# A change to a kernel

A Trainium2 kernel in Tile. Each change is traced through the code before it is run; then its result is given, and at the end why.

## The inputs

From the reference program:

~~~python
D_MODEL = 1024
BATCH = 1
SEQ = 512
DEPTH = 2
DEC_BATCH = 8
DEC_SEQ = 4
PAST_LEN = 256
PAGE_SIZE = 128
MIX = D_MODEL
MIX_A = MIX // 2
H_A = 4
DA = MIX_A // (2 * H_A)
DV_A = 2 * DA
MIX_B = MIX - MIX_A
H_B = 4
DB = MIX_B // H_B
HI = 8
DI = 64
TOPK_MAX = 256
QBLOCK = 128
MIX_C = MIX // 2
MIX_D = MIX - MIX_C
POOL_WINDOWS = (2, 4, 8, 16)
N_POOL_GROUPS = len(POOL_WINDOWS)
C_GROUP = MIX_C // N_POOL_GROUPS
POOL_BUF = max(POOL_WINDOWS) - 1
CHUNK = 128
D_GROUPS = 4
D_GROUP_W = MIX_D // D_GROUPS
D_FF = 4 * D_MODEL
N_EVEN = (DEPTH + 1) // 2
N_ODD = DEPTH // 2
ALPHA = (2 * DEPTH) ** 0.25
BETA = (8 * DEPTH) ** -0.25
EPS = 1e-5
E_SIZES = (2 * H_A * DA, 2 * H_A * DA, H_A * DV_A, H_B * DB, DB, DB, HI * DI, DI, HI)
E_COLS = sum(E_SIZES)
O_COLS = MIX_C + 2 * MIX_D
kernel_name = 'hybrid_diffattn_dsa_pool_sgu_step'
~~~

The reference program's inputs, by name, type and shape:

~~~text
x_prompt: float32 [1, 512, 1024]
x_sample: float32 [8, 4, 1024]
cache_a: float32 [1, 20, 128, 4, 256]
cache_b: float32 [1, 20, 128, 320]
state_pool: float32 [1, 8, 15, 512]
page_table: int32 [8, 2]
w_in_e: float32 [1, 1024, 2888]
lam_e: float32 [1, 4, 64]
subln_g: float32 [1, 128]
w_out_e: float32 [1, 1024, 1024]
w_in_o: float32 [1, 1024, 1536]
w_pool: float32 [1, 4, 128, 128]
pool_scale: float32 [1, 512]
sgu_g: float32 [1, 512]
sgu_b: float32 [1, 512]
w_s: float32 [1, 4, 128, 128]
b_s: float32 [1, 4, 128]
w_out_o: float32 [1, 1024, 1024]
w_mlp1: float32 [2, 1024, 4096]
w_mlp2: float32 [2, 4096, 1024]
ln_g: float32 [2, 2, 1024]
ln_b: float32 [2, 2, 1024]
~~~

## The kernel

This version passes the check below. Parts that the changes do not touch are left out, as marked.

~~~python
import math
from contextlib import ExitStack
import numpy as np
import concourse.bass as bass
import concourse.tile as tile
from concourse import mybir
from concourse._compat import with_exitstack
F32 = mybir.dt.float32
F32R = mybir.dt.float32r
I32 = mybir.dt.int32
AF = mybir.ActivationFunctionType
OP = mybir.AluOpType
AX = mybir.AxisListType
PSUM = bass.MemoryType.PSUM
NEG = -1.0e30
SENT = -3.0e38
BIG = 3.0e38
ALPHA = 4.0 ** 0.25
EPS = 1e-5
LAM_INIT = 0.8 - 0.6 * math.exp(0.0)
TH = (256, 288)
WIN = (2, 4, 8, 16)
SK, SV, SKB, SVB, SKI, SQ, SQB, SQI = 0, 4, 8, 9, 10, 11, 15, 19
WIDE = (1, 2, 4, 5, 6)
# ... lines 25 to 27 left out
def bcast_rows(ap, n):
    return bass.AP(tensor=ap.tensor, offset=ap.offset, ap=[[0, 128], [1, n]])
@with_exitstack
def step(ctx: ExitStack, tc, I, O):
    nc = tc.nc
    V, A, G, PE, SP = nc.vector, nc.scalar, nc.gpsimd, nc.tensor, nc.sync
    consts = ctx.enter_context(tc.tile_pool(name="consts", bufs=1))
    acts = ctx.enter_context(tc.tile_pool(name="acts", bufs=2))
    wp = ctx.enter_context(tc.tile_pool(name="wp", bufs=1))
    psum = ctx.enter_context(tc.tile_pool(name="psum", bufs=1, space=PSUM))
    def pmm():
        p = psum.tile([128, 512], F32, name="mm", bufs=3)
        return p
    def ps_s():
        p = psum.tile([128, 512], F32, name="s", bufs=2)
        return p
    def ps_t():
        p = psum.tile([128, 512], F32, name="t", bufs=2)
        return p
    def ps_o():
        p = psum.tile([128, 512], F32, name="o", bufs=1)
        return p
    NW = 3
    state = {"n": 0, "wide": None, "lo": "G"}
    later = []
    def flush():
        while later:
            later.pop(0)()
    def piece(src, cols=128, parts=1, dma=None):
        raw = wp.tile([128, 8, 128], F32, name="wraw", bufs=2)
# ... lines 58 to 66 left out
        hi = pool.tile([128, 8, 128], F32R, name="whi", bufs=nb)
        lo = pool.tile([128, 8, 128], F32R, name="wlo", bufs=nb)
        e = {"G": G, "V": V}[state["lo"][n % len(state["lo"])]]
        for i in range(parts):
            k = slice(8 // parts * i, 8 // parts * (i + 1))
            (dma or SP).dma_start(raw[:, k, :cols], src[:, k])
            A.activation(hi[:, k], raw[:, k], AF.Copy)
            e.tensor_sub(lo[:, k], raw[:, k], hi[:, k].bitcast(F32))
# ... lines 75 to 78 left out
    def proj(w, x, nk=8, w0=0, x0=0, pivot=None):
        wh, wl = w
        xh, xl = x
        p = pmm()
        o = p[:, :xh.shape[2]]
        for k in range(nk):
            PE.matmul(o, wh[:, w0 + k], xh[:, x0 + k], start=k == 0, stop=False)
            PE.matmul(o, wh[:, w0 + k], xl[:, x0 + k], start=False, stop=False)
            PE.matmul(o, wl[:, w0 + k], xh[:, x0 + k], start=False, stop=k == nk - 1 and pivot is None)
        if pivot is not None:
            PE.matmul(o, pivw, pivot, start=False, stop=True)
        return o
    def act_pair(name, hf):
        h = acts.tile([128, 8, TH[hf]], F32R, name=f"{name}h{hf}", bufs=1)
        l = acts.tile([128, 8, TH[hf]], F32R, name=f"{name}l{hf}", bufs=1)
        return h, l
    jp = consts.tile([128, 128], I32)
    G.iota(jp, pattern=[[1, 128]], base=0, channel_multiplier=-1)
    ident = consts.tile([128, 128], F32)
    V.tensor_scalar(ident, jp, 0.0, None, op0=OP.is_equal)
    ones = consts.tile([128, 128], F32)
    V.memset(ones, 1.0 / 1024.0)
    ones1 = consts.tile([128, 128], F32)
    V.memset(ones1, 1.0)
    pivw = consts.tile([128, 128], F32R)
    A.activation(pivw, ones1, AF.Copy, scale=-1.0 / 128.0)
    epsc = consts.tile([128, 1], F32)
    V.memset(epsc, EPS)
    mhalf = consts.tile([128, 4], F32)
    V.memset(mhalf, -0.5)
    lng = consts.tile([128, 2, 2, 8], F32)
    lnb = consts.tile([128, 2, 2, 8], F32)
    lnba = consts.tile([128, 2, 2, 8], F32)
    def ln_consts():
        SP.dma_start(lng, I["ln_g"])
        SP.dma_start(lnb, I["ln_b"])
        G.tensor_scalar(lnba, lnb, ALPHA, None, op0=OP.mult)
    X = [None, None]
    OA = [None, None]
    p1 = None
    Z = []
    def lnt(name, hf, bufs=1):
        t = (p1 if name != "rl" else state["wide"][0]).tile([128, TH[hf]], F32, name=f"{name}{hf}", bufs=bufs)
        return t
    class Norm:
        def __init__(self, hf, l, i, ps=None):
            self.hf, self.l, self.i = hf, l, i
            self.ps = ps
            self.zh = self.acc = self.q = None
            self.n = 0
        def add(self, m, w, x, **part):
# ... lines 130 to 133 left out
            if self.zh is None:
                self.zh = p1.tile([128, n], F32R, name=f"zh{hf}")
                A.activation(self.zh, z, AF.Copy)
                pv = (self.ps or ps_o)()[:, :n]
                PE.matmul(pv, pivw, self.zh, start=True, stop=True)
                V.tensor_add(z, z, pv)
            self.n += 1
            if self.n == 1:
# ... lines 142 to 144 left out
                return
            e = G if self.i == 0 and self.n < 7 else V
            last = self.acc
            if self.n == 2:
# ... lines 149 to 153 left out
            if self.n == 5:
                A.activation(p1.tile([128, 1], F32, name="warm"), sq[:, 0:1], AF.Sqrt)
        def finish(self, out=None, between=()):
# ... lines 157 to 162 left out
            if 4 * l + 2 * i + hf in WIDE:
                ms, qs = ((self.ps or p)()[:, :n] for p in (ps_t, ps_s))
                PE.matmul(ms, ones, self.acc, start=True, stop=True)
                PE.matmul(qs, ones, self.q, start=True, stop=True)
                mb, t, rb = lnt("mu", hf), lnt("q", hf), lnt("acc", hf)
                A.activation(t, ms, AF.Square)
# ... lines 169 to 176 left out
            else:
                blocks = [0, 128] + [160] * hf
                nb = len(blocks)
                st = (self.ps or ps_s)()
                for b, t0 in enumerate(blocks):
                    PE.matmul(st[:, b:b + 1], self.acc[:, t0:t0 + 128], ones[:, 0:1], start=True, stop=True)
                    PE.matmul(st[:, 3 + b:4 + b], self.q[:, t0:t0 + 128], ones[:, 0:1], start=True, stop=True)
                sb = p1.tile([128, 4, 3], F32, name=f"st{hf}")
                mu, q, r, t = (sb[:, j, :nb] for j in range(4))
# ... lines 186 to 194 left out
                def spread(v, ps, e):
                    o = ps()[:, :n]
                    for b, t0 in enumerate(blocks):
                        d = p1.tile([128, 128], F32, name="dg", bufs=3)
                        if e is A:
                            A.activation(d, ident, AF.Copy, scale=v[:, b:b + 1])
                        else:
                            e.tensor_scalar(d, ident, v[:, b:b + 1], None, op0=OP.mult)
                        if b < 2:
                            PE.matmul(o[:, t0:t0 + 128], ones1, d, start=True, stop=True)
                        else:
                            PE.matmul(o[:, 256:], ones1, d[:, 96:], start=True, stop=True)
                    return o
                mb = lnt("mu", hf)
                A.activation(mb, spread(mu, self.ps or ps_t, A), AF.Copy)
                rb = spread(r, self.ps or ps_s, V)
            if out is None:
                X[hf] = act_pair("xa", hf)
                xh, xl = X[hf]
            for m in range(8):
                g, b = lng[:, l, i, m:m + 1], lnb[:, l, i, m:m + 1]
                zm = z[:, m]
                (G if m % 2 else V).tensor_sub(zm, zm, mb)
                V.scalar_tensor_tensor(zm, zm, g, rb, op0=OP.mult, op1=OP.mult)
                if out is None:
                    A.activation(xh[:, m], zm, AF.Identity, bias=b)
                    V.scalar_tensor_tensor(xl[:, m], zm, b, xh[:, m].bitcast(F32), op0=OP.add, op1=OP.subtract)
                    A.activation(zm, zm, AF.Identity, bias=lnba[:, l, i, m:m + 1], scale=ALPHA)
                else:
                    A.activation(zm, zm, AF.Identity, bias=b)
                    if m % 2 or m == 6:
                        a = m - (m < 6)
                        SP.dma_start(out[:, a:m + 1], z[:, a:m + 1])
# ... lines 228 to 232 left out
    pk = ck.enter_context(tc.tile_pool(name="pk", bufs=1))
    with ExitStack() as c0:
        ce = c0.enter_context(ExitStack())
        pe = ce.enter_context(tc.tile_pool(name="pe", bufs=1, side="right"))
        p0 = c0.enter_context(tc.tile_pool(name="p0", bufs=1))
        NE = 9
        NS = 3
        def etile():
            e = p0.tile([128, 512], F32, name="e", bufs=NE)
            return e
        state["lo"] = "V"
        W0 = piece(I["w_kiw"], 72, dma=A)
        for hf in range(2):
            X[hf] = act_pair("xa", hf)
            n = 1 if hf else 2
            for k in range(0, 8, n):
                raw = etile()[:, :n * TH[hf]].rearrange("p (a b) -> p a b", a=n)
                (A if hf else SP).dma_start(raw, I[f"x{hf}"][:, k:k + n])
                A.activation(X[hf][0][:, k:k + n], raw, AF.Copy)
                V.tensor_sub(X[hf][1][:, k:k + n], raw, X[hf][0][:, k:k + n].bitcast(F32))
        later.append(ln_consts)
        tri = p0.tile([128, 512], F32)
        V.memset(tri[:, :384], 0.0)
        V.tensor_scalar(tri[:, 384:], jp, 0.0, NEG, op0=OP.is_gt, op1=OP.mult)
        pt_i = pe.tile([128, 16], I32)
        SP.dma_start(pt_i, bcast_rows(I["page_table"], 16))
        pt_f = pe.tile([128, 16], F32)
        V.tensor_copy(pt_f, pt_i)
        prow = pe.tile([128, 1], F32)
        G.iota(prow, pattern=[[0, 1]], base=0, channel_multiplier=1, allow_small_or_imprecise_dtypes=True)
        rows = pk.tile([128, 16], I32)
        V.tensor_scalar(rows, pt_f, 128.0, prow, op0=OP.mult, op1=OP.add)
        rows64 = pe.tile([128, 8], I32)
        for g in range(2):
            r_ = slice(64 * g, 64 * g + 64)
            V.tensor_scalar(rows64[r_], pt_f[r_, g::2], 64.0, prow[0:64], op0=OP.mult, op1=OP.add)
        def gather(out, src, i, r=rows):
            G.indirect_dma_start(out=out, out_offset=None, in_=src,
                                 in_offset=bass.IndirectOffsetOnAxis(ap=r[:, i:i + 1], axis=0))
        kx = pe.tile([128, 8, 128], F32)
        def g_kx(s):
            later.append(lambda: gather(kx[:, s], I["cache_i"], s, rows64))
        for s in range(8):
            g_kx(s)
        kvb = pe.tile([128, 8, 2, 256], F32)
        def g_kvb(i):
            later.append(lambda: gather(kvb[:, i // 2, i % 2], I["cache_b"], i))
        for i in range(16):
            g_kvb(i)
        lamr = pe.tile([128, 4, 64], F32)
        SP.dma_start(lamr.rearrange("p a b -> p (a b)"), bcast_rows(I["lam"], 256))
        lscr = pe.tile([128, 64], F32)
        ldot = pe.tile([128, 2], F32)
# ... lines 286 to 289 left out
        nlam = pk.tile([128, 1], F32)
        V.tensor_sub(nlam, ldot[:, 1:2], ldot[:, 0:1])
        V.tensor_scalar(nlam, nlam, -LAM_INIT, None, op0=OP.add)
        g08 = pk.tile([128, 1], F32)
        SP.dma_start(g08, I["subln_g"])
        V.tensor_scalar(g08, g08, 1.0 - LAM_INIT, None, op0=OP.mult)
        S = pk.tile([128, 23, 32], F32)
        wsrc = I["w_in_e"]
        cnt = {"w": 0, "ev": 0}
        def copy_out(out, in_):
            cnt["ev"] += 1
            if cnt["ev"] % 2:
                A.activation(out, in_, AF.Copy)
            else:
                V.tensor_copy(out, in_)
        def eproj(slot, name="e", bufs=NE):
            w = piece(wsrc[cnt["w"]])
            cnt["w"] += 1
            e = p0.tile([128, 512], F32, name=name, bufs=bufs)
            for hf in range(2):
                p = proj(w, X[hf])
                A.activation(e[:, 256 * hf:256 * hf + 256], p[:, :256], AF.Copy)
                if hf:
                    V.tensor_copy(S[:, slot], p[:, 256:])
            return e
        def vproj(slot):
            return eproj(slot, "v", 2)
        def stack_tile():
            t = p0.tile([128, 2, 512], F32R, name="st", bufs=NS)
            return t
        LOW, HIGH = slice(0, 64), slice(64, 128)
        KI = etile()
        KK = pe.tile([128, 2, 512], F32R)
        for hf in range(2):
            p = proj(W0, X[hf])
            c = slice(256 * hf, 256 * hf + 256)
            A.activation(KK[LOW, 0, c], p[LOW, :256], AF.Copy)
            A.activation(KK[HIGH, 0, c], p[LOW, :256], AF.Copy)
# ... lines 328 to 333 left out
        wn = pe.tile([128, 4, 8], F32)
        work = {}
        for qi in (3, 2, 1):
            pt = ps_t()
            PE.transpose(pt[:, :128], KI[:, 128 * qi:128 * qi + 128], ident)
            V.tensor_scalar(wn[:, qi], pt[:, 64:72], float(np.float32(8 ** -0.5)) * 0.125, None, op0=OP.mult)
            work[qi] = pe.tile([128, 128 * (qi + 1)], F32, name=f"wk{qi}")
        def index_scores(qi, c, U):
            L = 128 * (qi + 1)
            wk = work[qi]
            for par in range(2):
                h = 2 * c + par
                s = ps_s()
                for i in range(2):
                    PE.matmul(s[:, :L], U[:, par, 128 * qi:128 * qi + 128], KK[:, i, :L], start=i == 0, stop=i == 1)
                r = p0.tile([128, 512], F32, name="relu", bufs=2)
                A.activation(r[:, :L], s[:, :L], AF.Relu)
                V.scalar_tensor_tensor(wk, r[:, :L], wn[:, qi, h:h + 1], tri[:, 512 - L:] if h == 0 else wk,
                                       op0=OP.mult, op1=OP.add)
        def stacked(U, p, c):
            for par, (own_, other) in enumerate(((LOW, HIGH), (HIGH, LOW))):
                A.activation(U[own_, par, c], p[own_, :256], AF.Copy)
                V.tensor_sub(U[other, par, c], p[own_, :256], U[own_, par, c].bitcast(F32))
        def topk(wk, rounds):
            n = wk.shape[0]
            for _ in range(rounds):
                m8 = pe.tile([128, 8], F32, name="m8", bufs=4)
                V.max(m8[:n], wk)
                V.match_replace(wk, m8[:n], wk, SENT)
            V.tensor_scalar(wk, wk, SENT, NEG, op0=OP.not_equal, op1=OP.mult)
        for c in range(4):
            w = piece(wsrc[cnt["w"]])
            cnt["w"] += 1
            U = stack_tile()
            for hf in range(2):
                p = proj(w, X[hf])
                stacked(U, p, slice(256 * hf, 256 * hf + 256))
                if hf:
                    V.tensor_copy(S[:, SQI + c], p[:, 256:])
            for qi in (3, 2, 1):
                index_scores(qi, c, U)
        state["lo"] = "G"
        m32 = pe.tile([32, 8, 4], F32)
# ... lines 377 to 381 left out
        erep = pe.tile([32, 4, 32], F32)
        V.tensor_copy(erep, ident[:32, None, :32].to_broadcast([32, 4, 32]))
        erepb = pe.tile([32, 8, 4, 4], F32)
# ... lines 385 to 388 left out
        smask = pk.tile([128, 288], F32)
        V.memset(smask[:, :256], 0.0)
        pt = ps_t()
        PE.matmul(pt[:, :32], erepf, m32f, start=True, stop=True)
        V.tensor_copy(smask[:, 256:], pt[:, :32])
        selmb = pe.tile([128, 288], F32)
        def sample_index():
            qis = pe.tile([128, 8, 8, 4], F32)
# ... lines 397 to 401 left out
            pt = ps_t()
            PE.transpose(pt[:32, :128], S[:, SKI], ident)
            wns = pe.tile([32, 8], F32)
            V.tensor_scalar(wns, pt[:32, 64:72], float(np.float32(8 ** -0.5)) * 0.125, None, op0=OP.mult)
            selt = pe.tile([32, 8, 8, 4], F32)
            V.tensor_copy(selt, ident[:32, :32].rearrange("p (s t) -> p s t", t=4)[:, :, None, :]
                          .to_broadcast([32, 8, 8, 4]))
            V.tensor_mul(selt, selt, wns[:, None, :, None].to_broadcast([32, 8, 8, 4]))
            sel = pe.tile([128, 2, 32], F32)
            for st in range(2):
                pt = ps_t()
                PE.transpose(pt[:, :32], selt[:, 4 * st:4 * st + 4].rearrange("p s h t -> p (s h t)"),
                             ident[:32, :32])
                V.tensor_copy(sel[:, st], pt[:, :32])
            rs = []
            for st in range(2):
                d = [ps_s(), ps_s()]
                for s4 in range(4):
                    s = 4 * st + s4
                    for g in range(2):
                        PE.matmul(d[g][32 * s4:32 * s4 + 32, :128],
                                  qis[64 * g:64 * g + 64, s].rearrange("p h t -> p (h t)"),
                                  kx[64 * g:64 * g + 64, s], start=True, stop=True)
                PE.matmul(d[0][:, 128:160], qis[0:64, 4 * st:4 * st + 4].rearrange("p s h t -> p (s h t)"),
                          S[0:64, SKI], start=True, stop=True)
                r = p0.tile([128, 512], F32, name="relu", bufs=2)
                A.activation(r[:, 0:128], d[0][:, :128], AF.Relu)
                A.activation(r[:, 256:288], d[0][:, 128:160], AF.Relu)
                A.activation(r[:, 128:256], d[1][:, :128], AF.Relu)
                rs.append(r)
            sc = ps_t()
            for st in range(2):
                PE.matmul(sc[:32, :288], sel[:, st], rs[st][:, :288], start=st == 0, stop=st == 1)
            wks = pe.tile([32, 296], F32)
            V.memset(wks[:, 288:], SENT)
            V.memset(wks[:, 288:295], BIG)
            V.tensor_copy(wks[:, :256], sc[:32, :256])
            V.tensor_add(wks[:, 256:288], sc[:32, 256:288], m32f)
            return wks
        def sample_select(wks):
            topk(wks[:, :295], 9)
            pt = ps_t()
            PE.matmul(pt[:, :288], erepb.rearrange("p a b c -> p (a b c)"), wks[:, :288], start=True, stop=True)
            A.activation(selmb, pt[:, :288], AF.Copy)
        def soft(s, L, mask, scale, name, sums, pool=p0):
            sm = pool.tile([128, 512 if pool is p0 else 288], F32, name=name, bufs=2 if pool is p0 else 1)
            nb = pool.tile([128, 1], F32, name="nb", bufs=4)
            V.tensor_tensor_reduce(out=sm[:, :L], in0=s, in1=mask, scale=-scale, scalar=BIG,
                                   op0=OP.add, op1=OP.min, accum_out=nb)
            A.activation(sm[:, :L], sm[:, :L], AF.Exp, bias=nb, scale=-1.0, accum_out=sums)
            return sm
        def rms_rows(o, r1, n, w, pool=p0):
            on = pool.tile([128, n, 128], F32, name="on" + w, bufs=1)
            V.tensor_mul(on, o, r1[:, :, None].to_broadcast([128, n, 128]))
            sq = pool.tile([128, n, 128], F32, name="relu", bufs=2)
            A.activation(sq, on, AF.Square)
            ss = pool.tile([128, n], F32, name="ss" + w)
            V.tensor_reduce(ss, sq, axis=AX.X, op=OP.add)
            V.tensor_scalar(ss, ss, 1.0 / 128.0, EPS, op0=OP.mult, op1=OP.add)
            G.tensor_tensor(ss, ss, mhalf[:, :n], op=OP.pow)
            V.tensor_mul(on, on, ss[:, :, None].to_broadcast([128, n, 128]))
            return on
        for hf in range(2):
            OA[hf] = act_pair("ha", hf)
        def split_to(hf, ktile, cols, src, scale=None):
            oh, ol = OA[hf]
            c0_, c1_ = cols
            hi, lo = oh[:, ktile, c0_:c1_], ol[:, ktile, c0_:c1_]
            if scale is not None:
                A.activation(hi, src, AF.Copy, scale=scale)
                V.scalar_tensor_tensor(lo, src, scale, hi.bitcast(F32), op0=OP.mult, op1=OP.subtract)
            else:
                A.activation(hi, src, AF.Copy)
                V.tensor_sub(lo, src, hi.bitcast(F32))
        def diff_head(h):
            q = eproj(SQ + h)
            k = eproj(SK + h)
            v = vproj(SV + h)
            SP.dma_start(O["a_p"][h, 0], k)
            SP.dma_start(O["a_p"][h, 1], v)
            return q, k, v
        VN = {}
        def diff_values(h):
            pt = ps_t()
            for j in range(4):
                PE.transpose(pt[:, 128 * j:128 * j + 128], QKV[h][2][:, 128 * j:128 * j + 128], ident)
            VN[h] = p0.tile([128, 4, 128], F32, name="vn", bufs=2)
            A.activation(VN[h].rearrange("p a b -> p (a b)"), pt, AF.Copy)
        def diff_attn(h, qis):
            q, k, _ = QKV[h]
            n = len(qis)
            sums = p0.tile([128, 2, 4], F32, name="sums", bufs=2)
            o = ps_o()
            for i, qi in enumerate(qis):
                L = 128 * (qi + 1)
                e = []
                s2 = None
                for m in range(2):
                    if L > 256 or m == 0:
                        s2 = ps_s()
                    s = s2[:, 256:] if L <= 256 and m else s2
                    PE.matmul(s[:, :L], q[64 * m:64 * m + 64, 128 * qi:128 * qi + 128], k[64 * m:64 * m + 64, :L],
                              start=True, stop=True)
                    e.append(soft(s[:, :L], L, tri[:, 512 - L:], 0.125, f"sm{m}", sums[:, m, i:i + 1]))
                c = p0.tile([128, 1], F32, name="c", bufs=2)
                V.reciprocal(c, sums[:, 1, i:i + 1])
                V.scalar_tensor_tensor(c, c, nlam, sums[:, 0, i:i + 1], op0=OP.mult, op1=OP.mult)
                V.scalar_tensor_tensor(e[0][:, :L], e[1][:, :L], c, e[0][:, :L], op0=OP.mult, op1=OP.add)
                pt = ps_t()
                for j in range(qi + 1):
                    PE.transpose(pt[:, 128 * j:128 * j + 128], e[0][:, 128 * j:128 * j + 128], ident)
                at = p0.tile([128, 512], F32, name="at", bufs=2)
                copy_out(at[:, :L], pt[:, :L])
                for j in range(qi + 1):
                    PE.matmul(o[:, 128 * i:128 * i + 128], at[:, 128 * j:128 * j + 128], VN[h][:, j],
                              start=j == 0, stop=j == qi)
            r1 = p0.tile([128, 4], F32, name="r1", bufs=2)
            V.reciprocal(r1[:, :n], sums[:, 0, :n])
            on = rms_rows(o[:, :128 * n].rearrange("p (a b) -> p a b", a=n), r1[:, :n], n, "")
            pt = ps_t()
            for i in range(n):
                PE.transpose(pt[:, 128 * i:128 * i + 128], on[:, i], ident)
            for i in range(0, n, 2):
                split_to(qis[i] // 2, h, (0, 256), pt[:, 128 * i:128 * i + 256], g08)
        def sparse_block(qi, QB, KB, vbn):
            L = 128 * (qi + 1)
            mask = tri[:, 384:] if qi == 0 else work[qi]
            o = ps_o()
            for h in range(4):
                s = ps_s()
                PE.matmul(s[:, :L], QB[h][:, 128 * qi:128 * qi + 128], KB[:, :L], start=True, stop=True)
                su = p0.tile([128, 1], F32, name="su", bufs=2)
                e = soft(s[:, :L], L, mask, float(np.float32(128 ** -0.5)), f"sm{h % 2}", su)
                V.reciprocal(su, su)
                V.tensor_scalar(e[:, :L], e[:, :L], su, None, op0=OP.mult)
                pt = ps_t()
                for j in range(qi + 1):
                    PE.transpose(pt[:, 128 * j:128 * j + 128], e[:, 128 * j:128 * j + 128], ident)
                at = p0.tile([128, 512], F32, name="at", bufs=2)
                copy_out(at[:, :L], pt[:, :L])
                for j in range(qi + 1):
                    PE.matmul(o[:, 128 * h:128 * h + 128], vbn[:, j], at[:, 128 * j:128 * j + 128],
                              start=j == 0, stop=j == qi)
            oh, ol = OA[qi // 2]
            c0_ = 128 * (qi % 2)
            ov = o.rearrange("p (a b) -> p a b", a=4)
            hi, lo = oh[:, 4:8, c0_:c0_ + 128], ol[:, 4:8, c0_:c0_ + 128]
            A.activation(hi, ov, AF.Copy)
            V.tensor_sub(lo, ov, hi.bitcast(F32))
        QKV = {}
        B = {}
        def sparse_proj():
            B["K"] = eproj(SKB)
            v = vproj(SVB)
            SP.dma_start(O["b_p"][0], B["K"])
            SP.dma_start(O["b_p"][1], v)
            B["Q"] = [eproj(SQB + h) for h in range(4)]
            pt = ps_t()
            for j in range(4):
                PE.transpose(pt[:, 128 * j:128 * j + 128], v[:, 128 * j:128 * j + 128], ident)
            B["V"] = p0.tile([128, 4, 128], F32, name="vbn")
            A.activation(B["V"].rearrange("p a b -> p (a b)"), pt, AF.Copy)
        vsn = pk.tile([32, 5, 128], F32)
        def new_values(a, n):
            pt = ps_t()
            for i in range(n):
                j = a + i
                PE.transpose(pt[:32, 128 * i:128 * i + 128], S[:, SV + j if j < 4 else SVB], ident)
            V.tensor_copy(vsn[:, a:a + n].rearrange("p a b -> p (a b)"), pt[:32, :128 * n])
        def to_oa(ktile, n, src, scale):
            oh, ol = OA[1]
            hi, lo = oh[:, ktile:ktile + n, 256:], ol[:, ktile:ktile + n, 256:]
            i = src.rearrange("p (a b) -> p a b", a=n)
            if scale is not None:
                A.activation(hi, i, AF.Copy, scale=scale)
                V.scalar_tensor_tensor(lo, i, scale, hi.bitcast(F32), op0=OP.mult, op1=OP.subtract)
            else:
                A.activation(hi, i, AF.Copy)
                V.tensor_sub(lo, i, hi.bitcast(F32))
        def sample_sparse():
            z = stack_tile().bitcast(F32).rearrange("p a (b c d) -> p (a b) c d", b=2, c=2)
            G.memset(z, 0.0)
            def own(i):
                t = z[:, i]
                return bass.AP(tensor=t.tensor, offset=t.offset, ap=[list(t.ap[0]), [144, 2], [32, 4], [4, 4], [1, 4]])
            qz, attz = z[:, 2], (z[:, 0], z[:, 1])
            for q in range(2):
                V.tensor_copy(own(2)[:, q], S[:, SQB:SQB + 4, :].rearrange("p h (a q t) -> p q a h t", q=2, t=4)[:, q])
            sc = ps_s()
            strips = [slice(32 * a, 32 * a + 32) for a in range(4)]
            for q in range(2):
                for r_ in strips:
                    PE.matmul(sc[r_, 256:288], qz[:, q, r_], S[:, SKB], start=q == 0, stop=q == 1)
            for q in range(2):
                for a, r_ in enumerate(strips):
                    PE.matmul(sc[r_, :256], qz[:, q, r_], kvb[:, 2 * a + q, :, :128], start=q == 0, stop=q == 1)
            su = p0.tile([128, 1], F32, name="su", bufs=2)
            e = soft(sc[:, :288], 288, selmb, float(np.float32(128 ** -0.5)), "sm0", su)
            V.reciprocal(su, su)
            V.tensor_scalar(e[:, :288], e[:, :288], su, None, op0=OP.mult)
            pt = ps_t()
            for g in range(2):
                PE.transpose(pt[:, 128 * g:128 * g + 128], e[:, 128 * g:128 * g + 128], ident)
            PE.transpose(pt[:32, 256:384], e[:, 256:288], ident)
            atn = p0.tile([32, 128], F32, name="atn")
            V.tensor_copy(atn, pt[:32, 256:384])
            for g in range(2):
                for q in range(2):
                    copy_out(own(g)[:, q], pt[:, 128 * g:128 * g + 128].rearrange("p (a q h t) -> p q a h t", q=2, h=4,
                                                                                  t=4)[:, q])
            o = ps_o()
            for i in range(4):
                q, g = i // 2, i % 2
                for a, r_ in enumerate(strips):
                    PE.matmul(o[r_, :128], attz[g][:, q, r_], kvb[:, 2 * a + q, g, 128:], start=i == 0, stop=False)
            for r_ in strips:
                PE.matmul(o[r_, :128], atn[:, r_], vsn[:, 4], start=False, stop=True)
            ot = p0.tile([128, 128], F32, name="ot")
            A.activation(ot, o[:, :128], AF.Copy)
            pt = ps_t()
            PE.transpose(pt[:, :128], ot, ident)
            oh, ol = OA[1]
            v = pt[:, :128].rearrange("p (s h t) -> p h s t", h=4, t=4)
            hi, lo = (x[:, 4:8, 256:].rearrange("p h (s t) -> p h s t", t=4) for x in (oh, ol))
            A.activation(hi, v, AF.Copy)
            V.tensor_sub(lo, v, hi.bitcast(F32))
        def run(tok):
            k, x = tok[0], tok[1:]
            if k == "T":
                topk(work[int(x)], 16)
            elif tok == "PS":
                sparse_proj()
            elif k == "P":
                QKV[int(x)] = diff_head(int(x))
            elif k == "V":
                diff_values(int(x))
            elif k == "A":
                diff_attn(int(x[0]), {"": range(4), "a": (0, 1), "b": (2, 3)}[x[1:]])
            elif tok == "SI":
                B["w"] = sample_index()
            elif tok == "SS":
                sample_select(B["w"])
            elif tok == "SX":
                flush()
                new_values(4, 1)
                sample_sparse()
            elif k == "S":
                sparse_block(int(x), B["Q"], B["K"], B["V"])
            elif k == "L":
                state["lo"] = x
            elif tok == "D":
                next(B["sd"], None)
            elif k == "O":
                out_sparse(int(x))
            elif k == "+":
                j, hf = int(x[0]), "ab".index(x[1])
                if j not in W or x[2:] == "r":
                    W[j] = piece(I["w_out_e"][0, j])
                for i in range(2):
                    N[hf].add(2 * j + i, W[j], OA[hf], nk=4, w0=4 * i)
            elif k == "F":
                N["ab".index(x)].finish()
            else:
                raise ValueError(tok)
        for tok in ORDER1.split():
            run(tok)
        SP.dma_start(O["kv_s"], S[:, 0:11])
        ce.close()
        p1 = ctx.enter_context(tc.tile_pool(name="p1", bufs=1, side="right", reuse_waits="tile"))
        for hf in range(2):
            z = p1.tile([128, 8, TH[hf]], F32, name=f"z{hf}")
            SP.dma_start(z, I[f"x{hf}"])
            Z.append(z)
        pd = c0.enter_context(tc.tile_pool(name="pd", bufs=1, side="right", reuse_waits="tile"))
        def own(t):
            return bass.AP(tensor=t.tensor, offset=t.offset, ap=[list(t.ap[0]), [32, 4], [132, 8], [1, 4]])
        def pages(src):
            out = []
            n = 0
            for t_ in ("xah0", "xal0", "xah1", "xal1"):
                t = acts.tile([128, 4, 512], F32, name=t_, bufs=1)
                for i in range(4):
                    gather(t[:, i], I[src], n + i)
                n += 4
                out.append(t)
            return out
        def sample_diff():
            new_values(0, 4)
            attz = []
            for i in range(2):
                t = stack_tile().bitcast(F32).rearrange("p a (b c d) -> p (a b) c d", b=4, c=4)
                G.memset(t, 0.0)
                attz.append(t)
            qz = attz[0]
            V.tensor_copy(own(qz), S[:, SQ:SQ + 4, :].rearrange("p h (s t) -> p h s t", t=4))
            kpg = pages("cache_k")
            sums = pd.tile([128, 2], F32, name="ssums")
            e = []
            for j in range(2):
                r_ = slice(64 * j, 64 * j + 64)
                sc = pmm()
                for h in range(4):
                    PE.matmul(sc[32 * h:32 * h + 32, 256:288], S[r_, SQ + h], S[r_, SK + h], start=True, stop=True)
                for s in range(8):
                    for h in range(4):
                        PE.matmul(sc[32 * h:32 * h + 32, :256], qz[r_, s, h],
                                  kpg[s // 2][r_, s % 2 * 2:s % 2 * 2 + 2, 128 * h:128 * h + 128],
                                  start=s == 0, stop=s == 7)
                e.append(soft(sc[:, :288], 288, smask, 0.125, f"sm{j}", sums[:, j:j + 1], pd))
                yield
            vpg = pages("cache_v")
            cc = pd.tile([128, 1], F32, name="c")
            V.reciprocal(cc, sums[:, 1:2])
            V.scalar_tensor_tensor(cc, cc, nlam, sums[:, 0:1], op0=OP.mult, op1=OP.mult)
            V.scalar_tensor_tensor(e[0], e[1], cc, e[0], op0=OP.mult, op1=OP.add)
            pt = pmm()
            for g in range(2):
                PE.transpose(pt[:, 128 * g:128 * g + 128], e[0][:, 128 * g:128 * g + 128], ident)
            PE.transpose(pt[:32, 256:384], e[0][:, 256:288], ident)
            atn = pd.tile([32, 128], F32)
            V.tensor_copy(atn, pt[:32, 256:384])
            for g in range(2):
                copy_out(own(attz[g]), pt[:, 128 * g:128 * g + 128].rearrange("p (h s t) -> p h s t", h=4, t=4))
            yield
            o = pmm()
            for i in range(16):
                for h in range(4):
                    PE.matmul(o[32 * h:32 * h + 32, :128], attz[i % 2][:, i // 2, h],
                              vpg[i // 4][:, i % 4, 128 * h:128 * h + 128], start=i == 0, stop=False)
            for h in range(4):
                PE.matmul(o[32 * h:32 * h + 32, :128], atn[:, 32 * h:32 * h + 32], vsn[:, h], start=False, stop=True)
            yield
            r1 = pd.tile([128, 1], F32, name="r1s")
            V.reciprocal(r1, sums[:, 0:1])
            on = rms_rows(o[:, None, :128], r1, 1, "s", pd)
            pt = pmm()
            PE.transpose(pt[:, :128], on[:, 0], ident)
            to_oa(0, 4, pt[:, :128], g08)
        def out_sparse(j):
            w = piece(I["w_out_e"][1, j])
            for hf in range(2):
                for i in range(2):
                    p = proj(w, OA[hf], 4, 4 * i, 4)
                    z = Z[hf][:, 2 * j + i]
                    V.scalar_tensor_tensor(z, z, ALPHA, p, op0=OP.mult, op1=OP.add)
        B["sd"] = sample_diff()
        W = {}
        N = Norm(0, 0, 0, pmm), Norm(1, 0, 0)
        for tok in ORDER2.split():
            run(tok)
    ck.close()
    for tok in ORDER3.split():
        run(tok)
    def mlp(l, out=None):
        for c in range(4):
            W = [piece(I["w_mlp1"][l, 8 * c + m]) for m in range(8)]
            H = [None, None]
            for hf in range(2):
                H[hf] = act_pair("ha", hf)
                for m in range(8):
                    p = proj(W[m], X[hf])
                    t = lnt("rl", hf, 2)
                    A.activation(t, p, AF.Relu)
                    V.tensor_mul(t, t, t)
                    A.activation(H[hf][0][:, m], t, AF.Copy)
                    V.tensor_sub(H[hf][1][:, m], t, H[hf][0][:, m].bitcast(F32))
            W = [piece(I["w_mlp2"][l, c, m]) for m in range(8)]
            for hf in range(2):
                norm = Norm(hf, l, 1)
                for m in range(8):
                    if c < 3:
                        V.tensor_add(Z[hf][:, m], Z[hf][:, m], proj(W[m], H[hf]))
                    else:
                        norm.add(m, W[m], H[hf])
                if c == 3:
                    norm.finish(out=out[hf] if out else None)
    cw = ExitStack()
    state["wide"] = cw.enter_context(tc.tile_pool(name="w0", bufs=1, reuse_waits="tile")), 7
    state["lo"] = "G"
    state["n"] = 0
    mlp(0)
    cw.close()
    with ExitStack() as c1:
        p2 = c1.enter_context(tc.tile_pool(name="p2", bufs=1, reuse_waits="tile"))
        state["wide"] = p2, 1
        state["n"] = 0
        state["lo"] = "VG"
        wsm = p2.tile([128, 4, 128], F32)
        SP.dma_start(wsm, I["w_s"])
        G.affine_select(wsm, wsm, pattern=[[0, 4], [1, 128]], base=0, channel_multiplier=-1,
                        compare_op=OP.is_ge, fill=0.0)
        wpl = p2.tile([128, 4, 128], F32)
        SP.dma_start(wpl, I["w_pool"])
        psc = p2.tile([128, 4], F32)
        SP.dma_start(psc, I["pool_scale"])
        bsb = p2.tile([128, 4, 128], F32)
        SP.dma_start(bsb.rearrange("p a b -> p (a b)"), bcast_rows(I["b_s"], 512))
        sgg = p2.tile([128, 512], F32)
        SP.dma_start(sgg, bcast_rows(I["sgu_g"], 512))
        sgb = p2.tile([128, 512], F32)
        SP.dma_start(sgb, bcast_rows(I["sgu_b"], 512))
        wss = p2.tile([32, 4, 32], F32)
        G.memset(wss, 0.0)
        for s in range(8):
            SP.dma_start(wss[4 * s:4 * s + 4, :, 4 * s:4 * s + 4], I["w_s"][0:4, :, 0:4])
        G.affine_select(wss, wss, pattern=[[0, 4], [1, 32]], base=0, channel_multiplier=-1,
                        compare_op=OP.is_ge, fill=0.0)
        rcnt = p2.tile([128, 4, 16], F32)
# ... lines 810 to 813 left out
        xe = p2.tile([128, 4, 16 + 512], F32)
        V.memset(xe[:, :, :16], 0.0)
        xs = p2.tile([128, 4, 8, 19], F32)
        SP.dma_start(xs[:, :, :, 0:15], I["state"])
        C = [act_pair("ha", hf) for hf in range(2)]
        def norm_rows(src, out, n):
            st6 = p2.tile([128, 6], F32, name="st6", bufs=2)
            mv = p2.tile([128, 2], F32, name="mv", bufs=2)
            V.bn_stats(st6[:n], src)
            V.bn_aggr(mv[:n], st6[:n])
            rs = p2.tile([128, 1], F32, name="rs", bufs=2)
            V.tensor_scalar(rs[:n], mv[:n, 1:2], EPS, None, op0=OP.add)
            G.tensor_tensor(rs[:n], rs[:n], mhalf[:n, 0:1], op=OP.pow)
            V.tensor_scalar(out, src, mv[:n, 0:1], rs[:n], op0=OP.subtract, op1=OP.mult)
            e = G if n == 128 else V
            e.tensor_mul(out, out, sgg[:n])
            e.tensor_add(out, out, sgb[:n])
        def in_proj(w, hf):
            return proj(w, X[hf])
        def vu_tile(hf):
            t = p2.tile([128, 288], F32, name="vu", bufs=8)[:, :TH[hf]]
            return t
        def gelu(w, hf):
            t = vu_tile(hf)
            A.activation(t, proj(w, X[hf]), AF.Gelu_apprx_tanh)
            return t
        def vnorm(hf, vt):
            out = []
            for b in range(2):
                pt = ps_t()
                for g in range(4):
                    PE.transpose(pt[:, 128 * g:128 * g + 128], vt[g][:, 128 * b:128 * b + 128], ident)
                vn = p2.tile([128, 512], F32, name="vnn", bufs=4)
                norm_rows(pt, vn, 128)
                out.append(vn)
            return out
        def vmix(vns):
            out = []
            for vn in vns:
                p = ps_s()
                for g in range(4):
                    PE.matmul(p[:, 128 * g:128 * g + 128], vn[:, 128 * g:128 * g + 128], wsm[:, g],
                              start=True, stop=True)
                t = p2.tile([128, 4, 128], F32, name="gt", bufs=4)
                V.tensor_add(t, p.rearrange("p (a b) -> p a b", a=4), bsb)
                out.append(t)
            return out
        def sample_gate(vt):
# ... lines 862 to 864 left out
            vns = p2.tile([32, 512], F32)
            norm_rows(pt[:32], vns, 32)
            SP.dma_start(O["v_s"], vns)
            p = ps_s()
            for g in range(4):
                PE.matmul(p[:, 32 * g:32 * g + 32], vns[:, 128 * g:128 * g + 128], wss[:, g], start=True, stop=True)
            gs = p2.tile([128, 4, 8, 4], F32)
            for g in range(4):
# ... lines 873 to 875 left out
        def pooling(wt, g, hf):
# ... lines 877 to 880 left out
            pl = p2.tile([128, 288], F32, name="pl", bufs=8)[:, :TH[hf]]
            src, off, step_ = xe[:, g], base, 1
            while step_ < w:
                need = 256 + (w - 2 * step_)
                a = p2.tile([128, 272], F32, name="wa", bufs=2)
# ... lines 886 to 891 left out
            if hf == 0:
                t = p2.tile([128, 16], F32, name="wh", bufs=2)
                V.tensor_mul(t, src[:, off:off + 16], rcnt[:, g])
                V.tensor_sub(pl[:, :16], t, xe[:, g, 16:32])
            if hf:
# ... lines 897 to 899 left out
                while step_ < w:
                    need = 4 + (w - 2 * step_)
                    a = p2.tile([128, 8, 19], F32, name="wb", bufs=2)
# ... lines 903 to 910 left out
        def poolmix(hf, pls):
            for g, pl in enumerate(pls):
                q = ps_s()[:, :TH[hf]]
                PE.matmul(q, wpl[:, g], pl, start=True, stop=True)
                hi, lo_ = C[hf][0][:, g], C[hf][1][:, g]
                A.activation(hi, q, AF.Copy, scale=psc[:, g:g + 1])
                V.scalar_tensor_tensor(lo_, q, psc[:, g:g + 1], hi.bitcast(F32),
                                       op0=OP.mult, op1=OP.subtract)
        def gating(hf, us, gt):
            for g, u in enumerate(us):
                for b in range(2):
                    V.tensor_mul(u[:, 128 * b:128 * b + 128], u[:, 128 * b:128 * b + 128], gt[b][:, g])
                if hf:
                    V.tensor_mul(u[:, 256:], u[:, 256:], gt[2][:, g].rearrange("p s t -> p (s t)"))
                A.activation(C[hf][0][:, 4 + g], u, AF.Copy)
                V.tensor_sub(C[hf][1][:, 4 + g], u, C[hf][0][:, 4 + g].bitcast(F32))
        H2 = range(2)
        W = [piece(I["w_in_o"][8 + g]) for g in range(4)]
# ... lines 929 to 931 left out
        for g in range(4):
            W = piece(I["w_in_o"][g])
            for hf in H2:
                pl[hf].append(pooling(W, g, hf))
            if g < 2:
                vn[g] = vnorm(g, vt[g])
        us = [[], []]
        gt = [None, None]
        for g in range(4):
            W = piece(I["w_in_o"][4 + g])
            for hf in H2:
                us[hf].append(gelu(W, hf))
            if g < 2:
                gt[g] = vmix(vn[g])
                poolmix(g, pl[g])
            if g == 1:
                gt[1].append(sample_gate(vt[1]))
        for hf in H2:
            gating(hf, us[hf], gt[hf])
        SP.dma_start(O["pool_p"], xe[:, :, 16 + 497:])
        SP.dma_start(O["pool_s"], xs[:, :, :, 4:19])
    state["wide"] = ctx.enter_context(tc.tile_pool(name="w1", bufs=1, reuse_waits="tile")), 7
# ... lines 954 to 956 left out
    W = []
    for m in range(8):
        W.append(piece(I["w_out_o"][m]))
        nA.add(m, W[m], C[0])
        if m < 1:
# ... lines 962 to 965 left out
_OUT = {"y0": (128, 8, 256), "y1": (128, 8, 288), "a_p": (4, 2, 128, 512), "b_p": (3, 128, 512), "kv_s": (128, 11, 32),
        "pool_p": (128, 4, 15), "pool_s": (128, 4, 8, 15), "v_s": (32, 512)}
def _tiles(w, order=None):
    n = w.shape[1] // 128
    return w.reshape(8, 128, n, 128).transpose(2, 1, 0, 3)
def _feat(x):
    return x.T.reshape(8, 128, -1).transpose(1, 0, 2)
def _layout(i):
# ... lines 974 to 978 left out
    t = _tiles(w[:, :2816])
    q, k, v, qb, kb, vb, qi = (t[0:4], t[4:8], t[8:12], t[12:16], t[16:17], t[17:18], t[18:22])
    parts = [qi]
    for x in ORDER1.split():
        if x == "PS":
# ... lines 984 to 1014 left out
def kernel(**inputs):
# ... lines 1016 to 1019 left out
    I = {n: nc.dram_tensor("in_" + n, a.shape, mybir.dt.from_np(a.dtype), kind="ExternalInput").ap()
         for n, a in d.items()}
    O = {n: nc.dram_tensor("out_" + n, s, F32, kind="ExternalOutput").ap() for n, s in _OUT.items()}
    with tile.TileContext(nc, schedule_with_timeline_sim=True) as tc:
        step(tc, I, O)
    r = run_bass_kernel_spmd(nc, [{"in_" + n: a for n, a in d.items()}], core_ids=[0]).results[0]
# ... lines 1026 to 1040 left out
~~~

## The check

Each version is built for the chip and then run in the instruction-level simulator with its race detector on. The run must end, and the outputs must be finite and agree with the reference within bounds. A version can fail by a data race, a semaphore race, a deadlock, NaN or inf, wrong values, a read of memory that it has not written, or a refusal by the build. The simulator fills memory that was never written with NaN and refuses most reads of bytes that still belong to an earlier tile. Tile gives a tile its slot at its first write; tiles of one tag take their slots in the order in which the code first writes them, while other ready work may be reordered; a deadlock over slots is found when the kernel is built.

## Change 1, to the kernel above

~~~diff
--- before.py
+++ after.py
@@ -494,15 +494,11 @@
             o = ps_o()
             for i, qi in enumerate(qis):
                 L = 128 * (qi + 1)
-                e = []
-                s2 = None
+                s = ps_s(), ps_s()
                 for m in range(2):
-                    if L > 256 or m == 0:
-                        s2 = ps_s()
-                    s = s2[:, 256:] if L <= 256 and m else s2
-                    PE.matmul(s[:, :L], q[64 * m:64 * m + 64, 128 * qi:128 * qi + 128], k[64 * m:64 * m + 64, :L],
-                              start=True, stop=True)
-                    e.append(soft(s[:, :L], L, tri[:, 512 - L:], 0.125, f"sm{m}", sums[:, m, i:i + 1]))
+                    r_ = slice(64 * m, 64 * m + 64)
+                    PE.matmul(s[m][:, :L], q[r_, 128 * qi:128 * qi + 128], k[r_, :L], start=True, stop=True)
+                e = [soft(s[m][:, :L], L, tri[:, 512 - L:], 0.125, f"sm{m}", sums[:, m, i:i + 1]) for m in range(2)]
                 c = p0.tile([128, 1], F32, name="c", bufs=2)
                 V.reciprocal(c, sums[:, 1, i:i + 1])
                 V.scalar_tensor_tensor(c, c, nlam, sums[:, 0, i:i + 1], op0=OP.mult, op1=OP.mult)
@@ -696,19 +692,18 @@
             V.tensor_copy(own(qz), S[:, SQ:SQ + 4, :].rearrange("p h (s t) -> p h s t", t=4))
             kpg = pages("cache_k")
             sums = pd.tile([128, 2], F32, name="ssums")
-            e = []
-            for j in range(2):
-                r_ = slice(64 * j, 64 * j + 64)
-                sc = pmm()
-                for h in range(4):
-                    PE.matmul(sc[32 * h:32 * h + 32, 256:288], S[r_, SQ + h], S[r_, SK + h], start=True, stop=True)
-                for s in range(8):
-                    for h in range(4):
-                        PE.matmul(sc[32 * h:32 * h + 32, :256], qz[r_, s, h],
-                                  kpg[s // 2][r_, s % 2 * 2:s % 2 * 2 + 2, 128 * h:128 * h + 128],
-                                  start=s == 0, stop=s == 7)
-                e.append(soft(sc[:, :288], 288, smask, 0.125, f"sm{j}", sums[:, j:j + 1], pd))
-                yield
+            sc = pmm(), pmm()
+            tiles = [(h, j, slice(64 * j, 64 * j + 64)) for h in range(4) for j in range(2)]
+            for h, j, r_ in tiles:
+                PE.matmul(sc[j][32 * h:32 * h + 32, 256:288], S[r_, SQ + h], S[r_, SK + h], start=True, stop=True)
+            for s in range(8):
+                for h, j, r_ in tiles:
+                    PE.matmul(sc[j][32 * h:32 * h + 32, :256], qz[r_, s, h],
+                              kpg[s // 2][r_, s % 2 * 2:s % 2 * 2 + 2, 128 * h:128 * h + 128],
+                              start=s == 0, stop=s == 7)
+            yield
+            e = [soft(sc[j][:, :288], 288, smask, 0.125, f"sm{j}", sums[:, j:j + 1], pd) for j in range(2)]
+            yield
             vpg = pages("cache_v")
             cc = pd.tile([128, 1], F32, name="c")
             V.reciprocal(cc, sums[:, 1:2])
~~~

### Trace

1. The hunks in the diff's order.
   - `diff_attn`: two tiles of tag "s" (`ps_s`, bufs=2) are taken for every qi, where L <= 256 earlier put both maps in one tile. Both score matmuls now come before both `soft` calls.
   - `sample_diff`: two tiles of tag "mm" (`pmm`, bufs=3) are taken together. The j loop moves inside the h and s loops. The first `yield` moves to before the two `soft` calls, and a second one follows them.

2. `diff_attn`, values. With qi=0, L=128. For m=0, rows 0 to 63 of `q` and `k` go to `s[0][:, :128]`. For m=1, rows 64 to 127 go to `s[1][:, :128]`. Both matmuls use `start=True, stop=True`. Then `soft(s[m][:, :L], ..., f"sm{m}", sums[:, m, i:i + 1])` runs for m=0 and m=1. With qi=3, L=512 fills one 2 KiB bank exactly. Every column that `soft` reads has been written. The list `e` still holds map 0 then map 1, so `e[0]` and `e[1]` keep their meaning in the combination with `c`.

3. Can the two "s" slots deadlock? On the first trip `s[0]` and `s[1]` occupy both slots. The last reader of each is the `tensor_tensor_reduce` in its own `soft`, which writes `sm` and `nb` in SBUF. Neither call takes another "s" tile. The transposes use `ps_t` and the value matmuls use `ps_o`. On the second trip the m=0 matmul waits for a reduce from the first trip, which is written earlier in the code. The last trip is the same. If `sparse_block` follows, its `ps_s` waits on those same reads. No wait points forward, so this question closes on the reduce being the last reader.

4. Do the adjacent matmuls collide in PSUM? They contract over 64 rows each, at start partitions 0 and 64, so they sit in different row tiles and may overlap in the array. The Trainium skill's PSUM page forbids two row tiles in one bank × quadrant at once. `s[0]` and `s[1]` are separate live [128, 512] fp32 tiles, one bank each, so the rule is kept. It also removes the earlier shared bank, where the m=1 `start` cleared bits beside the m=0 columns.

5. `diff_attn`, SBUF tags. `sm0` and `sm1` have two buffers each and are used once per trip, as before. `nb` has four buffers and takes two per trip. Each `nb` is last read by its own Exp. `relu`, `at` and `c` are untouched. Nothing grows.

6. `sample_diff`, index order. `tiles` is (0,0), (0,1), (1,0), ..., (3,1), each with its row slice. The new-token matmuls write `sc[j][32h:32h+32, 256:288]` from `S[r_, SQ + h]` and `S[r_, SK + h]`. For s=0 the cache matmuls use `kpg[0][r_, 0:2, ...]`. For s=3 they use `kpg[1][r_, 2:4, ...]`, and for s=7 `kpg[3][r_, 2:4, ...]`. Each right operand is 2 × 128 = 256 columns, matching `:256`. These are the operands of the removed loop with j moved inward.

7. Do the accumulation bits survive the interleave? In one bank × quadrant (j, h) the sequence is: 256:288 with start, `:256` with start at s=0, then s=1 to 7 without start. The s=0 start clears the quadrant's bits but leaves the data in 256:288. Later matmuls touch only `:256`, whose bits s=0 has set. Between them come matmuls for the other j, in another bank, or another h, in another quadrant. Neither clears these bits. Within one bank all writers share one row tile (rows 64j on) and differ only by column tile. The two row tiles write two different banks, so this closes as well.

8. Who keeps the two "mm" slots, and for how long? `sc[0]` and `sc[1]` are first written in the first segment. They are last read by the reduces in the second segment, after a `yield`. Tokens run between the two "D" tokens therefore have one free slot of three. `ORDER2` is not among the printed lines, so each possible token is tested.
   - T: no PSUM.
   - S: `ps_s`, `ps_t`, `ps_o`.
   - O: `proj` gives one `p`, consumed by `V.scalar_tensor_tensor(z, z, ALPHA, p, ...)` before the next `proj`.
   - +: one `proj` result. For `N[0]`, `pv = (self.ps or ps_o)()` is then a second "mm" tile.

9. Can "+" on half a need two "mm" tiles at once? The printed part does `A.activation(self.zh, z, AF.Copy)`, then the `pv` matmul, then `V.tensor_add(z, z, pv)`. `z` has to be complete in SBUF before `zh`. The lines that consume the projection are left out (130 to 133 of `add`), but `add` reads nothing named p in the printed lines after them. One free slot then serves `p` and `pv` in turn.

10. Can "F" on half a need two? Norm(0, 0, 0, pmm) has 4l + 2i + hf = 0, and 0 is not in `WIDE = (1, 2, 4, 5, 6)`, so the branch with `ms, qs` both from `pmm` is not taken. The other branch takes `st`, whose statistics go to `sb` in SBUF. Part of that (186 to 194) is left out, but it precedes `spread`, which reads only `sb` slices. `spread(mu, ...)` is drained by an activation into `mb`. `spread(r, ...)` stays in PSUM as `rb` through the m loop and is freed at its end. That is one slot at a time. Half b uses `ps_o`, `ps_s` and `ps_t` in `finish`. Slots come from a free pool, so a held pair does not block reuse of the third. No cycle appears.

11. Does the number of segments change? Before, there were two yields in the loop, one after `copy_out` and one after the output matmuls: four yields, five segments. Now there is one after the scores, one after `e`, then the same two: also four and five. Each "D" after the second lands on the same code, and `to_oa` stays in the fifth segment, so OA columns 256 on are still written when `ORDER2` expects.

12. Page tiles and `attz`. `kpg` occupies "xah0" to "xal1" with bufs=1. All its readers are now in segment one. `vpg` still gathers at the start of segment three, after them, and Tile orders the reuse. `qz` is `attz[0]`, overwritten only by `copy_out(own(attz[g]), ...)` in segment three, after the score matmuls. Segments three and four hold one "mm" tile at most across a yield, as before.

13. Other objects in `pd`. `sums[:, 0:1]` and `sums[:, 1:2]` are written by the two Exp instructions before the reciprocal. `sm0` and `sm1` have one buffer each and are distinct. `nb` uses two of four. `smask` was filled earlier. The reduce keeps one PSUM input and one SBUF input, which is legal for VectorE.

14. Weighing. The riskiest new access is the pair `sc = pmm(), pmm()` held across a `yield`, which could starve "mm" users. It closes on the one-slot-at-a-time use in `out_sparse` and in the non-WIDE branch of `finish`. The residue is the hidden parts of `add` and `finish`, and `ORDER2`. Row-tile collisions close on the separate banks, and the arithmetic is the same. The forecast is that the version passes.

Verdict before the run: it passes the check (chance of passing: 88 in 100).

### Result

The version passed the check.

## Why change 1 passed

A near version failed with a data race:

~~~text
PsumBankConflict: PSUM bank conflict (core 0): PE WRITE(s_923) and the earlier PE WRITE(s_923) both use PSUM bank 5, partitions 0-31, and nothing orders them: the earlier instruction is PE instruction #439 and engine PE is only synchronized with PE instructions through #412. PSUM collision: two Tensor Engine matmuls from different row tiles (stationary operands at SBUF partitions 0 and 64, tiling mode 64x128) write the same PSUM bank quadrant (partitions 0-127 and 0-127) without ordering. The PE array runs different row tiles of one tiling mode concurrently; on trn2 this is NRT error 1004 (PSUM_COLLISION) at 4 or more fp32 columns per matmul and silently wrong sums at 1-2 columns.
[cut]
~~~

From that version to this one:

~~~diff
--- before.py
+++ after.py
@@ -495,6 +495,5 @@
             for i, qi in enumerate(qis):
                 L = 128 * (qi + 1)
-                s = ps_s()
-                s = s, s[:, 256:] if L <= 256 else ps_s()
+                s = ps_s(), ps_s()
                 for m in range(2):
                     r_ = slice(64 * m, 64 * m + 64)
@@ -694,17 +693,16 @@
             kpg = pages("cache_k")
             sums = pd.tile([128, 2], F32, name="ssums")
-            e = []
-            for j in range(2):
-                r_ = slice(64 * j, 64 * j + 64)
-                sc = pmm()
-                for h in range(4):
-                    PE.matmul(sc[32 * h:32 * h + 32, 256:288], S[r_, SQ + h], S[r_, SK + h], start=True, stop=True)
-                for s in range(8):
-                    for h in range(4):
-                        PE.matmul(sc[32 * h:32 * h + 32, :256], qz[r_, s, h],
-                                  kpg[s // 2][r_, s % 2 * 2:s % 2 * 2 + 2, 128 * h:128 * h + 128],
-                                  start=s == 0, stop=s == 7)
-                e.append(soft(sc[:, :288], 288, smask, 0.125, f"sm{j}", sums[:, j:j + 1], pd))
-                yield
+            sc = pmm(), pmm()
+            tiles = [(h, j, slice(64 * j, 64 * j + 64)) for h in range(4) for j in range(2)]
+            for h, j, r_ in tiles:
+                PE.matmul(sc[j][32 * h:32 * h + 32, 256:288], S[r_, SQ + h], S[r_, SK + h], start=True, stop=True)
+            for s in range(8):
+                for h, j, r_ in tiles:
+                    PE.matmul(sc[j][32 * h:32 * h + 32, :256], qz[r_, s, h],
+                              kpg[s // 2][r_, s % 2 * 2:s % 2 * 2 + 2, 128 * h:128 * h + 128],
+                              start=s == 0, stop=s == 7)
+            yield
+            e = [soft(sc[j][:, :288], 288, smask, 0.125, f"sm{j}", sums[:, j:j + 1], pd) for j in range(2)]
+            yield
             vpg = pages("cache_v")
             cc = pd.tile([128, 1], F32, name="c")
~~~

`diff_attn` could break most easily when L <= 256. The m=0 and m=1 score matmuls take stationary operands from partitions 0 to 63 and 64 to 127 of `q`, so they are different row tiles, and this version issues them back to back. `s = ps_s(), ps_s()` gives each its own [128, 512] fp32 tile, one full bank each.

The near version had `s = s, s[:, 256:] if L <= 256 else ps_s()`. For qi 0 and 1 both matmuls then wrote one bank of one "s" tile. Its message names that: two PE writes to `s_923`, bank 5, stationary partitions 0 and 64, nothing ordering them. Disjoint columns do not help. The rule is in both the message and the Trainium skill's PSUM page: different row tiles of one tiling mode may not write one bank × quadrant at the same time, and PE queue order is not enough.

The kernel before the change shared the bank too, but `soft` for m=0 stood between the two matmuls. The m=1 write had to wait for that VectorE read of the bank, which itself waited for the m=0 matmul.

In `sample_diff`, `sc = pmm(), pmm()` likewise gives each j, hence each row tile, its own bank, while the four h share a row tile and write different quadrants.

On a chip. No chip run of this version is shown, and a pass in the simulator leaves that open.

The trace in hindsight. Step 4 decided it, and step 7 did the same for `sample_diff`.

Step 8 is false in "each possible token is tested". `run` also handles others, such as P, whose `eproj` calls `proj` and takes "mm" tiles. That use drains each `p` before the next.

Step 10 is not supported in "Half b uses `ps_o`, `ps_s` and `ps_t` in `finish`", as far as `ps_o` goes. Half b gives index 1, in `WIDE`, and the printed lines there take `ps_t` and `ps_s`; `ps_o` stands in `add`.

Steps 9 and 10 rest on left-out lines of `add` and `finish`, and steps 8 and 11 on the unprinted `ORDER2`. The pass settles that the held pair of "mm" slots does not deadlock in this build.

To carry over. When a change issues matmuls from different row tiles back to back, check that each row tile writes its own PSUM tile. If they share a bank, look for an intervening wait, such as another engine's read of that bank, that the change may have removed.
